# A change to a kernel

A Trainium2 kernel in raw Bass. Each change is traced through the code before it is run; then its result is given, and at the end why.

## The inputs

From the reference program:

~~~python
D_MODEL = 2048
BATCH = 1
SEQ = 256
DEPTH = 1
GRID_W = 64
N_META = 16
EPS = 1e-6
NEG_INF = -1e30
NA_HEADS = 8
NA_HEAD_DIM = 128
NA_WIN_ROWS = 8
NA_WIN_COLS = 16
NA_COL_BLOCK = 16
NA_KEY_COLS = NA_COL_BLOCK + NA_WIN_COLS
MLA_HEADS = 8
MLA_Q_RANK = 512
MLA_KV_RANK = 256
MLA_NOPE_DIM = 128
MLA_ROPE_DIM = 64
MLA_V_DIM = 128
MLA_QK_DIM = MLA_NOPE_DIM + MLA_ROPE_DIM
ROPE_THETA = 10000.0
Q_BLOCK = 128
D_FF = 5632
CONV_W = 3
NA_WIDTH = NA_HEADS * NA_HEAD_DIM
MLA_WIDTH = MLA_HEADS * MLA_V_DIM
D_MIX = NA_WIDTH + MLA_WIDTH
IN_COLS = 3 * NA_WIDTH + MLA_Q_RANK + MLA_KV_RANK + MLA_ROPE_DIM
IN_SPLITS = [NA_WIDTH, 2 * NA_WIDTH, 3 * NA_WIDTH, 3 * NA_WIDTH + MLA_Q_RANK, 3 * NA_WIDTH + MLA_Q_RANK + MLA_KV_RANK]
HEAD_DIM = 128
MOBA_HEADS = 8
MOBA_BLOCK = 256
MOBA_TOPK = 3
MOBA_Q_CHUNK = 32
SB_HEADS = 8
SB_Q_BLOCK = 128
POOL_WINDOWS = (2, 4, 8, 16)
POOL_GROUPS = len(POOL_WINDOWS)
POOL_GROUP = 256
POOL_WIDTH = POOL_GROUP * POOL_GROUPS
N_BRANCH = 3
def setup_inputs(seed=0):
    out = dict(first_inputs(seed))
    for name, value in second_inputs(seed + 1).items():
        if name != "x":
            out[name + "_2"] = value
    return out
def setup_inputs(seed=0):
    import zlib
    import numpy as np
    out = dict(_drawn_inputs(seed))
    spreads = {}
    factors = {'conv_b': 8.0,
     'norm_mix_2': 6.208,
     'norm_ffn_2': 17.829,
     'pool_scale_2': 8.0,
     'norm_final_2': 7.919,
     'rel_bias_2': 4.884}
    for name, (base, spread) in spreads.items():
        noise = np.random.default_rng([zlib.crc32(name.encode()), seed]).standard_normal(out[name].shape)
        drawn = base * np.exp(spread * noise) if base else spread * noise
        out[name] = __import__('jax').numpy.asarray(drawn.astype(out[name].dtype))
    for name, factor in factors.items():
        out[name] = (out[name] * factor).astype(out[name].dtype)
    return out
~~~

## The kernel

This version passes the check below. Parts that the changes do not touch are left out, as marked.

~~~python
from contextlib import ExitStack
import numpy as np
import concourse.bass as bass
from concourse import mybir
F32 = mybir.dt.float32
F32R = mybir.dt.float32r
ACT = mybir.ActivationFunctionType
ALU = mybir.AluOpType
AX_X = mybir.AxisListType.X
P = 128
D = 2048
DB = D // P
META = 16
SEQ = 256
L = META + SEQ
Q0 = META - 2
NQ = L - Q0
QT = 3
QR = NQ // QT
KR = -(-L // 3)
KR2 = L - 2 * KR
LN_EXP = "natural_log_exp_and_others"
HEADS = 8
# ... lines 24 to 27 left out
GRID = 64
ROWS = SEQ // GRID
RPR, RPW = 15, 2 * GRID - 1
ROPE = 64
CQB, CKVB = 4, 2
MLA_QK = 192
# ... lines 34 to 36 left out
GC = 512
# ... lines 38 to 40 left out
CD = DB // 2
CF = FFB // 2
CH = HEADS // 2
VEC_SIZES = dict(mix_g=DB, ffn_g=DB, conv_w=3 * FFB, conv_b=FFB, cq_g=CQB, ckv_g=CKVB, na_q_g=1,
                 na_k_g=1, q_nope_g=1, q_rope_g=1, k_nope_g=1, k_rope_g=1, out_g=DB, mix2_g=DB,
                 ffn2_g=DB, final_g=DB, pool_scale=HEADS)
VEC = {name: sum(list(VEC_SIZES.values())[:i]) for i, name in enumerate(VEC_SIZES)}
NVEC = sum(VEC_SIZES.values())
class At:
    def __init__(self, n=0, g=0):
        self.n, self.g = n, g
    def past(self, chunks, groups):
        return At(self.n + chunks, self.g + groups)
class Turn:
    def __init__(self, at, i, chunks, groups):
        assert chunks % RING == 0
        self.first, self.i, self.chunks, self.groups = at, i, chunks, groups
def chunks_behind(at, j=0):
    return at.n + j if isinstance(at, At) else at.i * at.chunks + (at.first.n + j)
def groups_behind(at, per, j=0):
    return at.g * per + j if isinstance(at, At) else at.i * (at.groups * per) + (at.first.g * per + j)
def shifted(at, chunks, groups):
    if isinstance(at, At):
        return at.past(chunks, groups)
    return Turn(at.first.past(chunks, groups), at.i, at.chunks, at.groups)
# ... lines 66 to 71 left out
def build(nc, hT, wts, vecs, ident, ones, tril, triu, rot, cos_sin, rp, meta_b, na_mask, relT, onehot,
# ... lines 73 to 75 left out
    with ExitStack() as ctx:
        def sb(name, shape, dt=F32):
            return ctx.enter_context(nc.sbuf_tensor(name, shape, dt))
        def sem(name):
            return ctx.enter_context(nc.semaphore(name))
        h = sb("h", [P, DB, L])
        xh = sb("xh", [P, DB, L], F32R)
        xl = sb("xl", [P, DB, L], F32R)
# ... lines 84 to 86 left out
        vec = sb("vec", [P, NVEC])
        ident_s = sb("ident_s", [P, P])
        ones_s = sb("ones_s", [P, P])
        rstd = sb("rstd", [P, L])
        rs_a = sb("rs_a", [P, L])
# ... lines 92 to 99 stand in the diff
        BIG = 90496
        arena = (nc.sbuf_usable_end - BIG) // 32 * 32
        assert nc.sbuf_base <= arena
        def at(name, offset, shape, dt=F32):
            return nc.alloc_sbuf_tensor_at(name, shape, dt, offset=arena + offset)
        qkv = at("qkv", 0, [P, 3 * HEADS, L])
        mixah = at("mixah", 0, [P, HEADS, L], F32R)
        mixal = at("mixal", 8704, [P, HEADS, L], F32R)
# ... lines 108 to 110 left out
        knope = at("knope", 47872, [P, HEADS, L])
        vmla = at("vmla", 56576, [P, HEADS, L])
        qnope = at("qnope", 65280, [P, HEADS, L])
        mixbh = at("mixbh", 65280, [P, HEADS, L], F32R)
        mixbl = at("mixbl", 47872, [P, HEADS, L], F32R)
        T0 = 73984
        sq2 = at("sq2", T0, [P, 2, L])
        qn = at("qn", T0 + 2176, [P, L])
        kn = at("kn", T0 + 3264, [P, L])
        qr = at("qr", T0 + 4352, [ROPE, L])
        kr = at("kr", T0 + 5440, [ROPE, L])
        vc = at("vc", T0 + 6528, [P, L])
        vt = at("vt", T0 + 7616, [P, 3, P])
        sx = at("sx", T0 + 9152, [P, 3, L])
        pt = at("pt", T0 + 12416, [P, 3, NQ])
# ... lines 126 to 132 stand in the diff
        relT_s = at("relT_s", T0 + 6144, [BUCKETS, HEADS])
        bias = at("bias", 26112, [P, 3, L])
        mask_s = at("mask_s", 29376, [P, 3, L])
# ... lines 136 to 161 left out
        acc = ctx.enter_context(nc.psum_tensor("acc", [P, 4, 512], F32))
        aux = ctx.enter_context(nc.psum_tensor("aux", [P, 4, 512], F32))
        cos_s, sin_s, kpe, kpe_sq = (tab[:, k, :] for k in range(4))
# ... lines 165 to 169 left out
        bank_free = sem("bank_free")
# ... lines 171 to 175 left out
        ss_ready, ss_sum, rs_ready = sem("ss_ready"), sem("ss_sum"), sem("rs_ready")
# ... lines 177 to 180 left out
        bias_landed, bias_masked, bias_free = sem("bias_landed"), sem("bias_masked"), sem("bias_free")
        dist_landed, dist_sum, dist_ready, dist_stored = (
            sem("dist_landed"), sem("dist_sum"), sem("dist_ready"), sem("dist_stored"))
        mask_landed, tables_landed = sem("mask_landed"), sem("tables_landed")
        pool_step, pool_ready = sem("pool_step"), sem("pool_ready")
# ... lines 186 to 203 stand in the diff
        AT_KVUP = AT_QUP.past(6, 4)
        AT_QKV = AT_KVUP.past(4, 4)
        AT_OUTB = AT_QKV.past(6 * CD, 6)
# ... lines 207 to 222 left out
        def flat(ap):
            return ap.rearrange("p e n -> p (e n)")
# ... lines 225 to 308 left out
        def _(act):
            def high_part(at, j):
                j += AHEAD
                act.wait_ge(raw_landed[slot_of(at, j)], loads_of_slot(at, j) * 16)
                if not (isinstance(at, At) and at.n + j < RING):
                    act.wait_ge(chunk_used, chunks_behind(at, j - RING + 1))
                act.activation(whi[:, slot_of(at, j), :], raw[:, slot_of(at, j), :], ACT.Copy).then_inc(hi_ready, 1)
# ... lines 316 to 318 left out
            def inv_rms(dst, src, n_features, wait, wait_n, done):
                act.wait_ge(wait, wait_n)
                act.activation(dst, src, ACT.Ln, scale=1.0 / n_features, bias=eps_s[:, 0:1])
                act.drain()
                act.activation(dst, dst, ACT.Exp, scale=-0.5).then_inc(done, 1)
            def residual(at, b0, gain, cols, dst_cols, chunks, first=0):
                high_parts(at, chunks, first)
                for ob in range(4):
                    act.wait_ge(bank_free, groups_behind(at, 4, 4 + ob + 1))
                    if gain is not None:
                        act.activation(xh[:, bass.ds(b0 + ob, 1), dst_cols], h[:, bass.ds(b0 + ob, 1), cols],
                                       ACT.Copy, scale=vec[:, bass.ds(b0 + (VEC[gain] + ob), 1)])\
                            .then_inc(xh_ready, 1)
                n = cols.stop - cols.start
# ... lines 333 to 363 stand in the diff
            high_parts(At(-AHEAD, 0), AHEAD)
            for q in range(4):
# ... lines 366 to 371 left out
                act.activation(quad_b[:, :, :], h[:, 4 * q:4 * q + 4, :], ACT.Square).then_inc(sq_ready, 1)
# ... lines 373 to 375 left out
            def latent(at, k0, blocks, gain):
                act.wait_ge(bank_free, groups_behind(at, 4, 4 + 4))
# ... lines 378 to 380 left out
            latent(AT_CQ, 0, CQB, VEC["cq_g"]).then_inc(lat_hi, 1)
# ... lines 382 to 387 left out
            act.activation(kpe_sq, kpe, ACT.Square).then_inc(lat_hi, 1)
            for g, c in enumerate((2, 2, 1, 1)):
                high_parts(AT_QUP.past(sum((2, 2, 1, 1)[:g]), g), c)
            inv_rms(rs_b[:], aux[:, 3, 0:L], CKVB * P, lat_sum, 2, lat_rs)
            for g in range(4):
# ... lines 393 to 436 stand in the diff
            with act.Fori(1, 4) as i:
                residual(Turn(AT_OUTA, i, CH, 1), i * 4, "ffn_g", slice(Q0, L), slice(Q0, L), CH)
# ... lines 439 to 442 left out
            def ffn(start, turn0, k, before_silu):
                def turn(at, i, first):
# ... lines 445 to 447 left out
                    act.activation(quad_b[:, :, 0:SEQ], quad_b[:, :, 0:SEQ], ACT.Silu).then_inc(silu_out, 1)
                    high_parts(shifted(at, CD, 1), CD, before_silu)
                    act.wait_ge(bank_free, groups_behind(at, 4, 4 + 8))
                    act.activation(acth[:, bass.ds(i * 4, 4), :], quad_a[:, :, 0:SEQ], ACT.Copy).then_inc(act_hi, 1)
# ... lines 452 to 543 left out
        def _(dve):
            def low_part(at, j):
                j += AHEAD
                dve.wait_ge(hi_ready, chunks_behind(at, j + 1))
                dve.tensor_tensor(wlo[:, slot_of(at, j), :], raw[:, slot_of(at, j), :],
                                  whi[:, slot_of(at, j), :].bitcast(F32), ALU.subtract).then_inc(lo_ready, 1)
# ... lines 550 to 557 left out
            def times_rms(at, chunks, dst, cols, scale=None, rows=P):
                scale = rstd if scale is None else scale
                n = cols.stop - cols.start
                for ob in range(4):
                    wait_block(at, chunks, ob)
                    dve.tensor_tensor(dst(ob), acc[0:rows, ob, 0:n], scale[0:rows, cols], ALU.mult)\
                        .then_inc(bank_free, 1)
# ... lines 565 to 570 left out
            def residual(at, b0, chunks, gain, cols, dst_cols, xh0, sq0, scale=None, first=0):
                low_parts(at, chunks, first)
                n = cols.stop - cols.start
                for ob in range(4):
                    wait_block(at, chunks, ob)
                    src = acc[:, ob, 0:n]
                    if scale is not None:
                        dve.tensor_tensor(quad_a[:, ob, 0:n], src, scale[:, 0:n], ALU.mult)
                        dve.drain()
                        src = quad_a[:, ob, 0:n]
                    hb = flat(h[:, bass.ds(b0 + ob, 1), cols])
                    dve.tensor_tensor(hb, src, hb, ALU.add).then_inc(bank_free, 1)
# ... lines 583 to 593 left out
                add_squares(n).then_inc(x_ready, 1)
            def scaled_scores(a, hd, bias=None, bias_ready=None):
# ... lines 596 to 628 stand in the diff
            dve.sem_inc(bank_free, 4)
            dve.sem_inc(eps_ready, 1)
            for a in (MLA, NA, MOBA):
                dve.sem_inc(a.s["done"], 1)
# ... lines 633 to 643 left out
            dve.wait_ge(rs_ready, 1)
# ... lines 645 to 677 left out
            dve.drain()
            dve.tensor_tensor(kpe, kpe, kpe_g, ALU.add)
            for g in range(4):
                at = AT_KVUP.past(g, g)
                low_parts(at, 1)
                if g == 0:
                    dve.wait_ge(lat_rs, 2)
# ... lines 685 to 754 stand in the diff
                         lambda b: i * 4 + (DB + b), i + 5, rs_a)
            dve.memset(quad_a[:, :, NQ:NQ + 1], 0.0)
            def ffn(start, turn0, k, conv):
                c0 = Q0 if conv else META
                nt = L - c0
                def turn(at, i):
                    low_parts(at, CD)
                    dve.wait_ge(rs_ready, k)
                    times_rms(at, CD, lambda ob: (quad_a if conv else quad_b)[:, ob, 0:nt], slice(c0, L))
                    dve.drain()
                    if conv:
                        for tap in range(3):
                            low_part(shifted(at, CD, 1), tap)
                            if tap:
                                dve.drain()
# ... lines 770 to 906 left out
        def _(pe):
            def chunk(at, j, chunks, x_hi, x_lo, n, blocks=4, width=P, row=GC, per_chunk=2):
                slot = slot_of(at, j)
                pe.wait_ge(lo_ready, chunks_behind(at, j + 1))
                for ob in range(blocks):
                    if j == 0:
                        pe.wait_ge(bank_free, groups_behind(at, 4, ob + 1))
                    w = ROPE if blocks < 4 and ob == blocks - 1 else width
                    dst = acc[0:w, ob, 0:n]
                    for t in range(per_chunk):
                        c = t * row + ob * width
                        hi, lo = whi[:, slot, c:c + w], wlo[:, slot, c:c + w]
                        kt = j * per_chunk + t
                        pe.matmul(dst, hi, x_hi(kt), start=kt == 0, stop=False)
                        pe.matmul(dst, hi, x_lo(kt), start=False, stop=False)
                        last = pe.matmul(dst, lo, x_hi(kt), start=False, stop=kt == chunks * per_chunk - 1)
                    if j == chunks - 1 and ob < blocks - 1:
                        last.then_inc(block_done, 1 if ob < blocks - 2 else 5 - blocks)
                last.then_inc(chunk_used, 1)
            def group(at, chunks, *args, waits={}, **kwargs):
                for j in range(chunks):
# ... lines 928 to 936 stand in the diff
                        pe.wait_ge(x_ready, x0 + j // 2 + 1)
                    chunk(at, j, CD, x_hi, x_lo, n)
                    if j == CD - 2:
                        token_sums(x_ready, x0 + 4)
            def transpose_probabilities(a, hd):
# ... lines 942 to 948 stand in the diff
                pe.wait_ge(a.s["ptc"], hd + 1)
# ... lines 950 to 956 stand in the diff
                for kt, k, nk in tiles:
                    last = pe.transpose(aux[0:nk, 3, kt * P:kt * P + P], src[:, k:k + nk], ident_s[:])
                return last
            def x1(t):
                return lambda kt: t[:, kt, :]
            def x2(t):
                return lambda kt: t[:, kt, 0:SEQ]
            def xq(t):
                return lambda kt: t[:, kt, 0:NQ]
# ... lines 966 to 972 left out
            for j in range(CD):
                chunk(AT_CKV, j, CD, x1(xh), x1(xl), L, blocks=3)
                if j == 3:
                    pe.wait_ge(lat_hi, 1)
                    pe.wait_ge(rs_ready, 1)
# ... lines 978 to 990 left out
            pe.matmul(aux[0:ROPE, 2, 0:L], rot_s[:], kpe_g, start=True, stop=True).then_inc(kpe_rot, 1)
            pe.wait_ge(lat_ready, 2)
            for g in range(4):
# ... lines 994 to 1050 stand in the diff
            def ffn(start, c0, c1, n, x0):
                def turn(at, first):
                    xs = (lambda kt: xh[:, kt, c0:c0 + n], lambda kt: xl[:, kt, c0:c0 + n], n)
# ... lines 1054 to 1144 left out
def _chunks(w, c0, c1, rows=2, width=GC):
    part = w[:, c0:c1]
    if c1 - c0 < width:
        part = np.concatenate([part, np.zeros((w.shape[0], width - (c1 - c0)), w.dtype)], axis=1)
    n = w.shape[0] // (rows * P)
    return part.reshape(n, rows, P, width).transpose(0, 2, 1, 3).reshape(n, P, rows * width)
def _layout(inputs):
# ... lines 1152 to 1155 left out
    def groups(w, lo=0, hi=None):
        for c in range(lo, w.shape[1] if hi is None else hi, GC):
            stream.append(_chunks(w, c, c + GC))
    w_in = one["w_in"]
    q_cols = 3 * HEADS * P
# ... lines 1161 to 1164 left out
    rope_cols = q_up[:, :, P:].reshape(-1, HEADS * ROPE)
    for c in range(0, HEADS * ROPE, 4 * ROPE):
        stream.append(_chunks(rope_cols, c, c + 4 * ROPE, rows=4, width=4 * ROPE))
# ... lines 1168 to 1174 stand in the diff
        groups(one["w_gate"], c, c + GC)
        groups(one["w_up"], c, c + GC)
# ... lines 1177 to 1206 left out
        na_q_g=column(f["na_q_g"][0]), na_k_g=column(f["na_k_g"][0]),
        q_nope_g=column(f["mla_q_g"][0, :P]), q_rope_g=column(f["mla_q_g"][0, P:], ROPE),
        k_nope_g=column(f["mla_k_g"][0, :P]), k_rope_g=column(f["mla_k_g"][0, P:], ROPE),
        out_g=np.concatenate([_blocks(f["na_out_g"], HEADS), _blocks(f["mla_out_g"], HEADS)], axis=1),
# ... lines 1211 to 1217 left out
    rows = np.zeros((HEADS, RPR, RPW), rpb.dtype)
# ... lines 1219 to 1225 left out
    half = ROPE // 2
    rot = np.zeros((ROPE, ROPE), f4)
# ... lines 1228 to 1268 left out
~~~

## The check

Each version is built for the chip and then run in the instruction-level simulator with its race detector on. The run must end, and the outputs must be finite and agree with the reference within bounds. A version can fail by a data race, a semaphore race, a deadlock, NaN or inf, wrong values, a read of memory that it has not written, or a refusal by the build. The simulator fills memory that was never written with NaN and refuses most reads of bytes that still belong to an earlier tile.

## Change 1, to the kernel above

~~~diff
--- before.py
+++ after.py
@@ -92,8 +92,8 @@
         rs_b = sb("rs_b", [P, L])
         ss = sb("ss", [P, L])
         small = sb("small", [P, 4, 3])
-        quad_a = sb("quad_a", [P, 4, L])
-        quad_b = sb("quad_b", [P, 4, L])
+        quads = sb("quads", [P, 2, 4, L])
+        quad_a, quad_b = quads[:, 0], quads[:, 1]
         eps_s = sb("eps_s", [P, 1])
         rot_s = sb("rot_s", [ROPE, ROPE])
         tab = sb("tab", [ROPE, 4, L])
@@ -126,7 +126,19 @@
         sqr = at("sqr", T0 + 12416, [ROPE, L])
         qg = at("qg", T0 + 13504, [ROPE, L])
         osq = at("osq", T0 + 14592, [P, NQ])
+        oq = at("oq", T0, [P, 4, NQ])
         mq = at("mq", T0, [P, 3, SEQ])
+        sq2_na = at("sq2_na", 32640, [P, 2, L])
+        qn_na = at("qn_na", 34816, [P, L])
+        kn_na = at("kn_na", 35904, [P, L])
+        vc_na = at("vc_na", 36992, [P, L])
+        osq_na = at("osq_na", 38080, [P, NQ])
+        spare = quads[:].rearrange("p a e n -> p (a e n)")
+        sx_na = spare[:, 0:3 * L].rearrange("p (t n) -> p t n", t=3)
+        pt_na = spare[:, 3 * L:3 * (L + NQ)].rearrange("p (t n) -> p t n", t=3)
+        vt_na = spare[:, 3 * (L + NQ):3 * (L + NQ + P)].rearrange("p (t n) -> p t n", t=3)
+        small_na = spare[:, 3 * (L + NQ + P):3 * (L + NQ + P) + 12].rearrange("p (k t) -> p k t", k=4)
+        ss_na = rs_a
         dist = quad_a[0:HEADS].rearrange("p e n -> p (e n)")[:, 0:DISTS + 1]
         onehot_s = at("onehot_s", T0 + 2048, [BUCKETS, DISTS + 1])
         neg_s = at("neg_s", T0 + 4096, [HEADS, DISTS + 1])
@@ -186,18 +198,19 @@
         yb_hi, gate_out = sem("yb_hi"), sem("gate_out")
         m_sum, m_hi, m_ready = sem("m_sum"), sem("m_hi"), sem("m_ready")
         out_ready, stored = sem("out_ready"), sem("stored")
-        STEPS = ("sq", "sums", "rs", "qk", "vtp", "vt", "scores", "sx", "exp", "p", "pt", "ptc", "ptd", "pv", "out", "done")
+        STEPS = ("sq", "vc", "sums", "rot", "rs", "qk", "vtp", "vt", "scores", "sx", "exp", "p", "pt", "ptc", "ptd", "pv", "out", "done")
         S = {k: {s: sem(f"{k}_{s}") for s in STEPS} for k in ("na", "mla", "moba")}
         SB = {s: sem(f"sb_{s}") for s in ("copy", "z", "v", "zs", "ln", "sp", "cum", "u", "exp", "a", "pv", "out", "done")}
         class Att:
-            def __init__(self, kind, rows, tiles, keys, key_rows, scale):
+            def __init__(self, kind, rows, tiles, keys, key_rows, scale, sx, pt, vt, osq, small, ss):
+                self.sx, self.pt, self.vt, self.osq, self.small, self.ss = sx, pt, vt, osq, small, ss
                 self.kind, self.rows, self.tiles, self.keys, self.scale = kind, rows, tiles, keys, scale
                 self.nq = rows * tiles
                 self.kt = [(k // key_rows, k, min(key_rows, keys - k)) for k in range(0, keys, key_rows)]
                 self.s = S[kind]
-        NA = Att("na", QR, QT, L, KR, float(P) ** -0.5)
-        MLA = Att("mla", QR, QT, L, KR, float(MLA_QK) ** -0.5)
-        MOBA = Att("moba", P, SEQ // P, SEQ, P, float(P) ** -0.5)
+        NA = Att("na", QR, QT, L, KR, float(P) ** -0.5, sx_na, pt_na, vt_na, osq_na, small_na, ss_na)
+        MLA = Att("mla", QR, QT, L, KR, float(MLA_QK) ** -0.5, sx, pt, vt, osq, small, ss)
+        MOBA = Att("moba", P, SEQ // P, SEQ, P, float(P) ** -0.5, sx, pt, vt, osq, small, ss)
         AT_CQ = At()
         AT_CKV = AT_CQ.past(CD, 1)
         AT_QUP = AT_CKV.past(CD, 1)
@@ -333,31 +346,39 @@
                 act.activation(quad_b[:, :, 0:n], h[:, bass.ds(b0, 4), cols], ACT.Square).then_inc(sq_ready, 1)
             def exponentials(a, hd):
                 act.wait_ge(a.s["sx"], hd + 1)
-                src, scale = (aux, a.scale) if a is MLA else (sx, 1.0)
+                src, scale = (aux, a.scale) if a is MLA else (a.sx, 1.0)
                 for t in range(a.tiles):
-                    last = act.activation(sx[0:a.rows, t, 0:a.keys], src[0:a.rows, t, 0:a.keys], ACT.Exp,
-                                          bias=small[0:a.rows, 0, t:t + 1], scale=scale,
-                                          accum_out=small[0:a.rows, 1, t:t + 1])
+                    last = act.activation(a.sx[0:a.rows, t, 0:a.keys], src[0:a.rows, t, 0:a.keys], ACT.Exp,
+                                          bias=a.small[0:a.rows, 0, t:t + 1], scale=scale,
+                                          accum_out=a.small[0:a.rows, 1, t:t + 1])
                 last.then_inc(a.s["exp"], 1)
             def copy_transposed(a, hd):
                 act.wait_ge(a.s["pt"], hd + 1)
                 r = a.kt[0][2]
-                act.activation(pt[0:r, 0:2, 0:a.nq], aux[0:r, 0:2, 0:a.nq], ACT.Copy).then_inc(a.s["ptc"], 1)
+                act.activation(a.pt[0:r, 0:2, 0:a.nq], aux[0:r, 0:2, 0:a.nq], ACT.Copy).then_inc(a.s["ptc"], 1)
             def copy_values_transposed(a):
-                act.activation(flat(vt[0:KR, 0:2, :]), aux[0:KR, 3, 0:2 * P], ACT.Copy)
-                act.activation(vt[0:KR2, 2, :], aux[0:KR2, 3, 2 * P:3 * P], ACT.Copy).then_inc(a.s["vt"], 1)
+                act.activation(flat(a.vt[0:KR, 0:2, :]), aux[0:KR, 3, 0:2 * P], ACT.Copy)
+                act.activation(a.vt[0:KR2, 2, :], aux[0:KR2, 3, 2 * P:3 * P], ACT.Copy).then_inc(a.s["vt"], 1)
             def outputs(a, hd, dst, gain):
                 act.wait_ge(a.s["pv"], hd + 1)
                 act.activation(flat(dst[:, bass.ds(hd, 1), 0:NQ]), aux[:, 3, 0:NQ], ACT.Copy,
                                scale=vec[:, bass.ds(hd + gain, 1)])
-                act.activation(osq[:], aux[:, 3, 0:NQ], ACT.Square).then_inc(a.s["out"], 1)
+                act.activation(a.osq[:], aux[:, 3, 0:NQ], ACT.Square).then_inc(a.s["out"], 1)
             def mla_squares(hd):
                 act.activation(sq2[:, 0, :], flat(qnope[:, bass.ds(hd, 1), :]), ACT.Square)
                 act.activation(sq2[:, 1, :], flat(knope[:, bass.ds(hd, 1), :]), ACT.Square)
+                act.activation(vc[:], flat(vmla[:, bass.ds(hd, 1), :]), ACT.Copy)
+            def mla_rope_squares(hd):
                 act.activation(sqr[:], flat(qrope[:, bass.ds(hd, 1), :]), ACT.Square)
                 act.activation(qg[:], flat(qrope[:, bass.ds(hd, 1), :]), ACT.Copy,
-                               scale=vec[0:ROPE, VEC["q_rope_g"]:VEC["q_rope_g"] + 1])
-                act.activation(vc[:], flat(vmla[:, bass.ds(hd, 1), :]), ACT.Copy).then_inc(MLA.s["sq"], 1)
+                               scale=vec[0:ROPE, VEC["q_rope_g"]:VEC["q_rope_g"] + 1]).then_inc(MLA.s["sq"], 1)
+            def na_squares(hd):
+                act.wait_ge(bank_free, 4 + 4 * (AT_QKV.g + 3 * (hd // 4) + 2))
+                act.activation(sq2_na[:], qkv[:, 0:2 * HEADS, :].rearrange("p (s e) n -> p s e n", e=HEADS)
+                               [:, :, hd, :], ACT.Square).then_inc(NA.s["sq"], 1)
+            def na_values(hd):
+                act.wait_ge(bank_free, 4 + 4 * (AT_QKV.g + 3 * (hd // 4) + 3))
+                act.activation(vc_na[:], qkv[:, 2 * HEADS + hd, :], ACT.Copy).then_inc(NA.s["vc"], 1)
             act.preload_act_table_set(LN_EXP)
             act.wait_ge(vec_landed, 16)
             act.wait_ge(eps_ready, 1)
@@ -393,44 +414,66 @@
                 high_parts(AT_KVUP.past(g, g), 1)
             act.wait_ge(dist_ready, 1)
             act.wait_ge(bank_free, 4 + 4 * AT_QKV.g)
-            with act.Fori(0, 2) as i:
-                at = Turn(AT_QKV, i, 3 * CD, 3)
-                for j in range(3 * CD):
-                    hd, step = i * 4 + j // 6, j % 6
-                    if step == 0:
-                        mla_squares(hd)
-                    high_part(at, j)
-                    if step == 0:
-                        inv_rms(sq2[:], aux[:, 0:2, 0:L], MLA_QK, MLA.s["sums"], hd + 1, MLA.s["rs"])
-                        copy_values_transposed(MLA)
-                    elif step == 3:
-                        exponentials(MLA, hd)
-                    elif step == 4:
-                        copy_transposed(MLA, hd)
-                    elif step == 5:
-                        outputs(MLA, hd, mixbh, VEC["out_g"] + HEADS)
-            def na_squares(hd):
-                act.activation(sq2[:], qkv[:, 0:2 * HEADS, :].rearrange("p (s e) n -> p s e n", e=HEADS)
-                               [:, :, bass.ds(hd, 1), :].rearrange("p s e n -> p s (e n)"), ACT.Square)
-                act.activation(vc[:], flat(qkv[:, bass.ds(hd + 2 * HEADS, 1), :]), ACT.Copy).then_inc(NA.s["sq"], 1)
-            def na_turn(at, i, last):
-                for k in range(2):
-                    hd = i * 2 + k
-                    inv_rms(sq2[:], aux[:, 0:2, 0:L], P, NA.s["sums"], hd + 1, NA.s["rs"])
-                    high_part(at, 2 * k)
-                    exponentials(NA, hd)
-                    act.wait_ge(NA.s["vtp"], hd + 1)
-                    copy_values_transposed(NA)
-                    high_part(at, 2 * k + 1)
-                    copy_transposed(NA, hd)
-                    if not (last and k == 1):
-                        na_squares(hd + 1)
-                    outputs(NA, hd, mixah, VEC["out_g"])
-            na_squares(0)
-            inv_rms(rs_b[:, 0:NQ], aux[:, 3, Q0:L], HEADS * P, ss_sum, 2, rs_ready)
-            with act.Fori(0, 3) as i:
-                na_turn(Turn(AT_OUTB, i, CH, 1), i, False)
-            na_turn(AT_OUTB.past(3 * CH, 3), 3, True)
+            mla_squares(0)
+            for j in range(6 * CD):
+                hd, step = j // 6, j % 6
+                na = hd - 4
+                if step == 0:
+                    if hd:
+                        outputs(MLA, hd - 1, mixbh, VEC["out_g"] + HEADS)
+                    mla_rope_squares(hd)
+                    if na >= 0:
+                        inv_rms(sq2_na[:], aux[:, 0:2, 0:L], P, NA.s["sums"], na + 1, NA.s["rs"])
+                    high_part(AT_QKV, j)
+                    if na >= 0:
+                        na_values(na)
+                elif step == 1:
+                    inv_rms(sq2[:], aux[:, 0:2, 0:L], MLA_QK, MLA.s["sums"], hd + 1, MLA.s["rs"])
+                    copy_values_transposed(MLA)
+                    high_part(AT_QKV, j)
+                elif step == 2:
+                    high_part(AT_QKV, j)
+                    if na >= 0:
+                        act.wait_ge(NA.s["vtp"], na + 1)
+                        copy_values_transposed(NA)
+                        exponentials(NA, na)
+                elif step == 3:
+                    high_part(AT_QKV, j)
+                    exponentials(MLA, hd)
+                elif step == 4:
+                    if na >= 0:
+                        copy_transposed(NA, na)
+                    high_part(AT_QKV, j)
+                    if na >= -1:
+                        na_squares(na + 1)
+                else:
+                    if na >= 0:
+                        outputs(NA, na, mixah, VEC["out_g"])
+                    copy_transposed(MLA, hd)
+                    high_part(AT_QKV, j)
+                    if hd + 1 < HEADS:
+                        mla_squares(hd + 1)
+            for hd in range(4, HEADS):
+                at = AT_OUTB.past((hd - 4) * CH, hd - 4)
+                if hd == 4:
+                    outputs(MLA, HEADS - 1, mixbh, VEC["out_g"] + HEADS)
+                else:
+                    outputs(NA, hd - 1, mixah, VEC["out_g"])
+                inv_rms(sq2_na[:], aux[:, 0:2, 0:L], P, NA.s["sums"], hd + 1, NA.s["rs"])
+                high_part(at, 0)
+                na_values(hd)
+                high_part(at, 1)
+                exponentials(NA, hd)
+                if hd == 4:
+                    inv_rms(rs_b[:, 0:NQ], aux[:, 3, Q0:L], HEADS * P, ss_sum, 2, rs_ready)
+                high_part(at, 2)
+                if hd + 1 < HEADS:
+                    na_squares(hd + 1)
+                act.wait_ge(NA.s["vtp"], hd + 1)
+                copy_values_transposed(NA)
+                copy_transposed(NA, hd)
+                high_part(at, 3)
+            outputs(NA, HEADS - 1, mixah, VEC["out_g"])
             high_parts(AT_OUTA, 2)
             inv_rms(rs_a[:, 0:NQ], aux[:, 3, Q0:L], HEADS * P, ss_sum, 3, rs_ready)
             residual(AT_OUTA, 0, "ffn_g", slice(Q0, L), slice(Q0, L), CH, 2)
@@ -596,33 +639,58 @@
                 R, T, K = a.rows, a.tiles, a.keys
                 dve.wait_ge(a.s["scores"], hd + 1)
                 if bias is None:
-                    dve.tensor_reduce(small[0:R, 3, 0:T], aux[0:R, 0:T, 0:K], AX_X, ALU.max, negate=True)
+                    dve.tensor_reduce(a.small[0:R, 3, 0:T], aux[0:R, 0:T, 0:K], AX_X, ALU.max, negate=True)
                     dve.drain()
-                    dve.tensor_scalar(small[0:R, 0, 0:T], small[0:R, 3, 0:T], a.scale, None, ALU.mult)\
+                    dve.tensor_scalar(a.small[0:R, 0, 0:T], a.small[0:R, 3, 0:T], a.scale, None, ALU.mult)\
                         .then_inc(a.s["sx"], 1)
                     return
                 dve.wait_ge(*bias_ready)
-                dve.scalar_tensor_tensor(sx[0:R, 0:T, 0:K], aux[0:R, 0:T, 0:K], a.scale, bias[0:R, 0:T, 0:K],
+                dve.scalar_tensor_tensor(a.sx[0:R, 0:T, 0:K], aux[0:R, 0:T, 0:K], a.scale, bias[0:R, 0:T, 0:K],
                                          ALU.mult, ALU.add).then_inc(bias_free, 1)
                 dve.drain()
-                dve.tensor_reduce(small[0:R, 0, 0:T], sx[0:R, 0:T, 0:K], AX_X, ALU.max, negate=True)\
+                dve.tensor_reduce(a.small[0:R, 0, 0:T], a.sx[0:R, 0:T, 0:K], AX_X, ALU.max, negate=True)\
                     .then_inc(a.s["sx"], 1)
             def probabilities(a, hd):
                 R, T, K = a.rows, a.tiles, a.keys
                 dve.wait_ge(a.s["exp"], hd + 1)
-                dve.reciprocal(small[0:R, 2, 0:T], small[0:R, 1, 0:T])
+                dve.reciprocal(a.small[0:R, 2, 0:T], a.small[0:R, 1, 0:T])
                 dve.drain()
                 for t in range(T):
-                    last = dve.tensor_scalar(sx[0:R, t, 0:K], sx[0:R, t, 0:K], small[0:R, 2, t:t + 1], None, ALU.mult)
+                    last = dve.tensor_scalar(a.sx[0:R, t, 0:K], a.sx[0:R, t, 0:K], a.small[0:R, 2, t:t + 1], None,
+                                             ALU.mult)
                 last.then_inc(a.s["p"], 1)
             def copy_transposed(a, hd):
                 dve.wait_ge(a.s["pt"], hd + 1)
-                dve.tensor_copy(pt[0:KR2, 2, 0:a.nq], aux[0:KR2, 2, 0:a.nq]).then_inc(a.s["ptd"], 1)
+                dve.tensor_copy(a.pt[0:KR2, 2, 0:a.nq], aux[0:KR2, 2, 0:a.nq]).then_inc(a.s["ptd"], 1)
             def outputs(a, hd, hi, lo, gain):
                 dve.wait_ge(a.s["out"], hd + 1)
                 dve.scalar_tensor_tensor(flat(lo[:, bass.ds(hd, 1), 0:NQ]), aux[:, 3, 0:NQ], vec[:, bass.ds(hd + gain, 1)],
                                          flat(hi[:, bass.ds(hd, 1), 0:NQ]).bitcast(F32), ALU.mult, ALU.subtract)
-                dve.tensor_tensor(ss[:, Q0:L], ss[:, Q0:L], osq[:], ALU.add).then_inc(a.s["done"], 1)
+                dve.tensor_tensor(a.ss[:, Q0:L], a.ss[:, Q0:L], a.osq[:], ALU.add).then_inc(a.s["done"], 1)
+            def mla_rotate(hd):
+                dve.wait_ge(MLA.s["sums"], hd + 1)
+                dve.tensor_tensor(sqr[:], aux[0:ROPE, 2, 0:L], sin_s, ALU.mult).then_inc(MLA.s["rot"], 1)
+                dve.tensor_tensor(qg[:], qg[:], cos_s, ALU.mult)
+            def mla_normed(hd):
+                dve.wait_ge(MLA.s["rs"], hd + 1)
+                dve.scalar_tensor_tensor(qn[:, 0:NQ], flat(qnope[:, bass.ds(hd, 1), Q0:L]),
+                                         vec[:, VEC["q_nope_g"]:VEC["q_nope_g"] + 1], sq2[:, 0, Q0:L],
+                                         ALU.mult, ALU.mult)
+                dve.tensor_tensor(sqr[:], sqr[:], qg[:], ALU.add)
+                dve.scalar_tensor_tensor(kn[:], flat(knope[:, bass.ds(hd, 1), :]),
+                                         vec[:, VEC["k_nope_g"]:VEC["k_nope_g"] + 1], sq2[:, 1, :],
+                                         ALU.mult, ALU.mult)
+                dve.tensor_tensor(kr[:], kpe, sq2[0:ROPE, 1, :], ALU.mult)
+                dve.drain()
+                dve.tensor_tensor(qr[:, 0:NQ], sqr[:, Q0:L], sq2[0:ROPE, 0, Q0:L], ALU.mult)\
+                    .then_inc(MLA.s["qk"], 1)
+            def na_normed(hd):
+                dve.wait_ge(NA.s["rs"], hd + 1)
+                dve.scalar_tensor_tensor(qn_na[:, 0:NQ], qkv[:, hd, Q0:L],
+                                         vec[:, VEC["na_q_g"]:VEC["na_q_g"] + 1], sq2_na[:, 0, Q0:L], ALU.mult, ALU.mult)
+                dve.scalar_tensor_tensor(kn_na[:], qkv[:, HEADS + hd, :],
+                                         vec[:, VEC["na_k_g"]:VEC["na_k_g"] + 1], sq2_na[:, 1, :], ALU.mult, ALU.mult)\
+                    .then_inc(NA.s["qk"], 1)
             dve.memset(eps_s[:], EPS)
             dve.memset(ss[:], 0.0)
             dve.drain()
@@ -685,70 +753,78 @@
                 times_rms(at, 1, lambda ob: (knope if g < 2 else vmla)[:, 4 * (g % 2) + ob, :], slice(0, L), rs_b)
             dve.wait_ge(dist_sum, 1)
             dve.tensor_tensor(dist, aux[0:HEADS, 0, 0:DISTS + 1], neg_s[:], ALU.add).then_inc(dist_ready, 1)
-            with dve.Fori(0, 2) as i:
-                start = Turn(AT_QKV, i, 3 * CD, 3)
-                for j in range(3 * CD):
-                    hd, step = i * 4 + j // 6, j % 6
+            dve.memset(ss_na[:], 0.0)
+            dve.wait_ge(dist_stored, 16)
+            for j in range(6 * CD):
+                hd, step = j // 6, j % 6
+                na = hd - 4
+                def evict_group():
                     if j % CD == CD - 1:
-                        at = shifted(start, j - CD + 1, j // CD)
-                        times_rms(at, CD, lambda ob: flat(qkv[:, bass.ds(i * 12 + (j // CD * 4 + ob), 1), :]), slice(0, L))
-                    if step == 1:
-                        dve.wait_ge(MLA.s["rs"], hd + 1)
-                        dve.scalar_tensor_tensor(qn[:, 0:NQ], flat(qnope[:, bass.ds(hd, 1), Q0:L]),
-                                                 vec[:, VEC["q_nope_g"]:VEC["q_nope_g"] + 1], sq2[:, 0, Q0:L],
-                                                 ALU.mult, ALU.mult)
-                        dve.tensor_tensor(qg[:], qg[:], cos_s, ALU.mult)
-                        dve.tensor_tensor(sqr[:], aux[0:ROPE, 2, 0:L], sin_s, ALU.mult)
-                        dve.scalar_tensor_tensor(kn[:], flat(knope[:, bass.ds(hd, 1), :]),
-                                                 vec[:, VEC["k_nope_g"]:VEC["k_nope_g"] + 1], sq2[:, 1, :],
-                                                 ALU.mult, ALU.mult)
-                        dve.tensor_tensor(kr[:], kpe, sq2[0:ROPE, 1, :], ALU.mult)
-                        dve.drain()
-                        dve.tensor_tensor(sqr[:], sqr[:], qg[:], ALU.add)
-                        dve.drain()
-                        dve.tensor_tensor(qr[:, 0:NQ], sqr[:, Q0:L], sq2[0:ROPE, 0, Q0:L], ALU.mult)\
-                            .then_inc(MLA.s["qk"], 1)
-                    low_part(start, j)
-                    if step == 2:
-                        scaled_scores(MLA, hd)
-                    elif step == 3:
-                        probabilities(MLA, hd)
-                    elif step == 4:
-                        copy_transposed(MLA, hd)
-                    elif step == 5:
-                        outputs(MLA, hd, mixbh, mixbl, VEC["out_g"] + HEADS)
-            dve.drain()
-            dve.sem_inc(ss_ready, 1)
-            dve.wait_ge(rs_ready, 2)
-            dve.memset(ss[:], 0.0)
-            dve.wait_ge(dist_stored, 16)
-            with dve.Fori(0, 4) as i:
-                at = Turn(AT_OUTB, i, CH, 1)
-                for k in range(2):
-                    hd = i * 2 + k
-                    dve.wait_ge(NA.s["rs"], hd + 1)
-                    dve.scalar_tensor_tensor(qn[:, 0:NQ], flat(qkv[:, bass.ds(hd, 1), Q0:L]),
-                                             vec[:, VEC["na_q_g"]:VEC["na_q_g"] + 1], sq2[:, 0, Q0:L], ALU.mult, ALU.mult)
-                    dve.scalar_tensor_tensor(kn[:], flat(qkv[:, bass.ds(hd + HEADS, 1), :]),
-                                             vec[:, VEC["na_k_g"]:VEC["na_k_g"] + 1], sq2[:, 1, :], ALU.mult, ALU.mult)\
-                        .then_inc(NA.s["qk"], 1)
-                    low_part(at, 2 * k)
-                    scaled_scores(NA, hd, bias, (bias_masked, hd + 1))
-                    probabilities(NA, hd)
-                    low_part(at, 2 * k + 1)
-                    copy_transposed(NA, hd)
-                    outputs(NA, hd, mixah, mixal, VEC["out_g"])
+                        half, part = divmod(j // CD, 3)
+                        times_rms(AT_QKV.past(j - CD + 1, j // CD), CD,
+                                  lambda ob: qkv[:, part * HEADS + 4 * half + ob, :], slice(0, L))
+                if step == 0:
+                    if hd:
+                        outputs(MLA, hd - 1, mixbh, mixbl, VEC["out_g"] + HEADS)
+                    low_part(AT_QKV, j)
+                    if na >= 0:
+                        na_normed(na)
+                elif step == 1:
+                    mla_rotate(hd)
+                    low_part(AT_QKV, j)
+                    evict_group()
+                    mla_normed(hd)
+                elif step == 2:
+                    if na >= 0:
+                        scaled_scores(NA, na, bias, (bias_masked, na + 1))
+                    low_part(AT_QKV, j)
+                elif step == 3:
+                    if na >= 0:
+                        probabilities(NA, na)
+                    scaled_scores(MLA, hd)
+                    low_part(AT_QKV, j)
+                    evict_group()
+                elif step == 4:
+                    if na >= 0:
+                        copy_transposed(NA, na)
+                    probabilities(MLA, hd)
+                    low_part(AT_QKV, j)
+                else:
+                    copy_transposed(MLA, hd)
+                    if na >= 0:
+                        outputs(NA, na, mixah, mixal, VEC["out_g"])
+                    low_part(AT_QKV, j)
+                    evict_group()
+            for hd in range(4, HEADS):
+                at = AT_OUTB.past((hd - 4) * CH, hd - 4)
+                if hd == 4:
+                    outputs(MLA, HEADS - 1, mixbh, mixbl, VEC["out_g"] + HEADS)
+                    dve.drain()
+                    dve.sem_inc(ss_ready, 1)
+                else:
+                    outputs(NA, hd - 1, mixah, mixal, VEC["out_g"])
+                na_normed(hd)
+                low_part(at, 0)
+                scaled_scores(NA, hd, bias, (bias_masked, hd + 1))
+                low_part(at, 1)
+                probabilities(NA, hd)
+                low_part(at, 2)
+                copy_transposed(NA, hd)
+                low_part(at, 3)
+                if hd == 4:
+                    dve.wait_ge(rs_ready, 2)
+                    dve.memset(ss[:], 0.0)
                 for ob in range(4):
                     wait_block(at, CH, ob)
-                    dve.tensor_tensor(quad_a[:, ob, 0:NQ], acc[:, ob, 0:NQ], rs_b[:, 0:NQ], ALU.mult).then_inc(bank_free, 1)
+                    dve.tensor_tensor(oq[:, ob, :], acc[:, ob, 0:NQ], rs_b[:, 0:NQ], ALU.mult).then_inc(bank_free, 1)
                 dve.drain()
-                hq = h[:, bass.ds(i * 4, 4), Q0:L]
-                dve.tensor_tensor(hq, hq, quad_a[:, :, 0:NQ], ALU.add)
+                hq = h[:, 4 * (hd - 4):4 * (hd - 3), Q0:L]
+                dve.tensor_tensor(hq, hq, oq[:], ALU.add)
+            outputs(NA, HEADS - 1, mixah, mixal, VEC["out_g"])
             dve.drain()
             dve.sem_inc(ss_ready, 1)
             low_parts(AT_OUTA, 2)
             dve.wait_ge(rs_ready, 3)
-            dve.memset(ss[:], 0.0)
             residual(AT_OUTA, 0, CH, "ffn_g", slice(Q0, L), slice(Q0, L), lambda b: DB + b, 5, rs_a, 2)
             with dve.Fori(1, 4) as i:
                 residual(Turn(AT_OUTA, i, CH, 1), i * 4, CH, "ffn_g", slice(Q0, L), slice(Q0, L),
@@ -928,9 +1004,9 @@
                     if j in waits:
                         pe.wait_ge(*waits[j])
                     chunk(at, j, chunks, *args, **kwargs)
-            def token_sums(wait, n_wait):
+            def token_sums(wait, n_wait, of=ss):
                 pe.wait_ge(wait, n_wait)
-                pe.matmul(aux[:, 3, 0:L], ones_s[:], ss[:], start=True, stop=True).then_inc(ss_sum, 1)
+                pe.matmul(aux[:, 3, 0:L], ones_s[:], of[:], start=True, stop=True).then_inc(ss_sum, 1)
             def norm_in_first_group(at, x_hi, x_lo, n, x0):
                 for j in range(CD):
                     if j % 2 == 0:
@@ -942,7 +1018,7 @@
                 pe.wait_ge(a.s["p"], hd + 1)
                 for t in range(a.tiles):
                     for kt, k, nk in a.kt:
-                        last = pe.transpose(aux[0:nk, kt, t * a.rows:(t + 1) * a.rows], sx[0:a.rows, t, k:k + nk],
+                        last = pe.transpose(aux[0:nk, kt, t * a.rows:(t + 1) * a.rows], a.sx[0:a.rows, t, k:k + nk],
                                             ident_s[0:a.rows, 0:a.rows])
                 last.then_inc(a.s["pt"], 1)
             def weigh_values(a, hd):
@@ -950,7 +1026,7 @@
                 if len(a.kt) > 2:
                     pe.wait_ge(a.s["ptd"], hd + 1)
                 for kt, k, nk in a.kt:
-                    last = pe.matmul(aux[:, 3, 0:a.nq], vt[0:nk, kt, :], pt[0:nk, kt, 0:a.nq], start=kt == 0,
+                    last = pe.matmul(aux[:, 3, 0:a.nq], a.vt[0:nk, kt, :], a.pt[0:nk, kt, 0:a.nq], start=kt == 0,
                                      stop=kt == len(a.kt) - 1)
                 last.then_inc(a.s["pv"], 1)
             def transpose_values(src, tiles):
@@ -994,57 +1070,88 @@
                 group(AT_KVUP.past(g, g), 1, lambda kt: lath[:, CQB + kt, :], lambda kt: latl[:, CQB + kt, :], L)
             pe.wait_ge(dist_landed, 48)
             pe.matmul(aux[0:HEADS, 0, 0:DISTS + 1], relT_s[:], onehot_s[:], start=True, stop=True).then_inc(dist_sum, 1)
-            with pe.Fori(0, 2) as i:
-                start = Turn(AT_QKV, i, 3 * CD, 3)
-                for j in range(3 * CD):
-                    chunk(shifted(start, j // CD * CD, j // CD), j % CD, CD, x1(xh), x1(xl), L)
-                    hd, step = i * 4 + j // 6, j % 6
-                    if step == 0:
-                        pe.wait_ge(MLA.s["sq"], hd + 1)
-                        pe.wait_ge(MLA.s["done"], hd + 1)
-                        for k in range(2):
-                            pe.matmul(aux[:, k, 0:L], ones_s[:], sq2[:, k, :], start=True, stop=False)
-                        transpose_values(vc, MLA.kt)
-                        for k in range(2):
-                            pe.matmul(aux[:, k, 0:L], ones_s[0:ROPE, :], sqr[:] if k == 0 else kpe_sq, start=False, stop=True)
-                        pe.matmul(aux[0:ROPE, 2, 0:L], rot_s[:], qg[:], start=True, stop=True)\
-                            .then_inc(MLA.s["sums"], 1)
-                    elif step == 2:
-                        pe.wait_ge(MLA.s["qk"], hd + 1)
-                        for t in range(QT):
-                            pe.matmul(aux[0:QR, t, 0:L], qn[:, t * QR:(t + 1) * QR], kn[:], start=True, stop=False)
-                        for t in range(QT):
-                            last = pe.matmul(aux[0:QR, t, 0:L], qr[:, t * QR:(t + 1) * QR], kr[:], start=False, stop=True)
-                        last.then_inc(MLA.s["scores"], 1)
-                    elif step == 4:
-                        transpose_probabilities(MLA, hd)
-                    elif step == 5:
-                        weigh_values(MLA, hd)
-            token_sums(ss_ready, 1)
-            with pe.Fori(0, 4) as i:
-                at = Turn(AT_OUTB, i, CH, 1)
+            def mla_sums(hd):
+                pe.wait_ge(MLA.s["sq"], hd + 1)
+                pe.wait_ge(MLA.s["done"], hd + 1)
                 for k in range(2):
-                    hd = i * 2 + k
-                    pe.wait_ge(NA.s["sq"], hd + 1)
-                    for s in range(2):
-                        last = pe.matmul(aux[:, s, 0:L], ones_s[:], sq2[:, s, :], start=True, stop=True)
-                    last.then_inc(NA.s["sums"], 1)
-                    chunk(at, 2 * k, CH, xq(mixbh), xq(mixbl), NQ)
-                    pe.wait_ge(NA.s["qk"], hd + 1)
-                    for t in range(QT):
-                        last = pe.matmul(aux[0:QR, t, 0:L], qn[:, t * QR:(t + 1) * QR], kn[:], start=True, stop=True)
-                    last.then_inc(NA.s["scores"], 1)
-                    pe.wait_ge(NA.s["done"], hd + 1)
-                    if k == 0:
+                    pe.matmul(aux[:, k, 0:L], ones_s[:], sq2[:, k, :], start=True, stop=False)
+                transpose_values(vc, MLA.kt)
+                for k in range(2):
+                    pe.matmul(aux[:, k, 0:L], ones_s[0:ROPE, :], sqr[:] if k == 0 else kpe_sq, start=False, stop=True)
+                pe.matmul(aux[0:ROPE, 2, 0:L], rot_s[:], qg[:], start=True, stop=True).then_inc(MLA.s["sums"], 1)
+            def mla_scores(hd):
+                pe.wait_ge(MLA.s["qk"], hd + 1)
+                for t in range(QT):
+                    pe.matmul(aux[0:QR, t, 0:L], qn[:, t * QR:(t + 1) * QR], kn[:], start=True, stop=False)
+                for t in range(QT):
+                    last = pe.matmul(aux[0:QR, t, 0:L], qr[:, t * QR:(t + 1) * QR], kr[:], start=False, stop=True)
+                last.then_inc(MLA.s["scores"], 1)
+            def na_sums(hd):
+                pe.wait_ge(NA.s["sq"], hd + 1)
+                for s in range(2):
+                    last = pe.matmul(aux[:, s, 0:L], ones_s[:], sq2_na[:, s, :], start=True, stop=True)
+                last.then_inc(NA.s["sums"], 1)
+            def na_scores(hd):
+                pe.wait_ge(NA.s["qk"], hd + 1)
+                for t in range(QT):
+                    last = pe.matmul(aux[0:QR, t, 0:L], qn_na[:, t * QR:(t + 1) * QR], kn_na[:], start=True, stop=True)
+                last.then_inc(NA.s["scores"], 1)
+            def na_values(hd):
+                pe.wait_ge(NA.s["vc"], hd + 1)
+                pe.wait_ge(NA.s["done"], hd + 1)
+                transpose_values(vc_na, NA.kt).then_inc(NA.s["vtp"], 1)
+            for j in range(6 * CD):
+                chunk(AT_QKV.past(j // CD * CD, j // CD), j % CD, CD, x1(xh), x1(xl), L)
+                hd, step = j // 6, j % 6
+                na = hd - 4
+                if step == 0:
+                    if na >= 0:
+                        pe.wait_ge(NA.s["rs"], na + 1)
+                    mla_sums(hd)
+                elif step == 1 and na >= 0:
+                    pe.wait_ge(MLA.s["rs"], hd + 1)
+                    pe.wait_ge(MLA.s["rot"], hd + 1)
+                    na_scores(na)
+                    pe.wait_ge(MLA.s["vt"], hd + 1)
+                    na_values(na)
+                elif step == 2:
+                    if na >= 0:
+                        pe.wait_ge(NA.s["sx"], na + 1)
+                    mla_scores(hd)
+                elif step == 3 and na >= 0:
+                    pe.wait_ge(MLA.s["exp"], hd + 1)
+                    transpose_probabilities(NA, na)
+                elif step == 4:
+                    if na >= 0:
+                        weigh_values(NA, na)
+                    transpose_probabilities(MLA, hd)
+                elif step == 5:
+                    if na >= 0:
+                        pe.wait_ge(NA.s["done"], na + 2)
+                    weigh_values(MLA, hd)
+                    if na >= -1:
+                        na_sums(na + 1)
+            for hd in range(4, HEADS):
+                at = AT_OUTB.past((hd - 4) * CH, hd - 4)
+                for j in range(CH):
+                    chunk(at, j, CH, xq(mixbh), xq(mixbl), NQ)
+                    if j == 0:
+                        na_scores(hd)
+                        pe.wait_ge(MLA.s["done"], HEADS + 1)
+                    elif j == 1 and hd == 4:
+                        token_sums(ss_ready, 1)
+                    elif j == 2:
                         pe.wait_ge(rs_ready, 2)
-                    transpose_values(vc, NA.kt).then_inc(NA.s["vtp"], 1)
-                    chunk(at, 2 * k + 1, CH, xq(mixbh), xq(mixbl), NQ)
-                    transpose_probabilities(NA, hd)
-                    weigh_values(NA, hd)
+                        na_values(hd)
+                        transpose_probabilities(NA, hd)
+                    elif j == 3:
+                        weigh_values(NA, hd)
+                        if hd + 1 < HEADS:
+                            na_sums(hd + 1)
             for j in range(CH):
                 pe.wait_ge(NA.s["done"], 2 * j + 3)
                 if j == 2:
-                    token_sums(ss_ready, 2)
+                    token_sums(ss_ready, 2, ss_na)
                 chunk(AT_OUTA, j, CH, xq(mixah), xq(mixal), NQ)
             with pe.Fori(1, 4) as i:
                 group(Turn(AT_OUTA, i, CH, 1), CH, xq(mixah), xq(mixal), NQ)
@@ -1168,7 +1275,9 @@
     kv_up = one["w_kv_up"].reshape(-1, HEADS, 2, P)
     groups(kv_up[:, :, 0].reshape(-1, HEADS * P))
     groups(kv_up[:, :, 1].reshape(-1, HEADS * P))
-    groups(w_in, 0, q_cols)
+    for c in range(0, HEADS * P, GC):
+        for part in range(3):
+            groups(w_in, part * HEADS * P + c, part * HEADS * P + c + GC)
     groups(one["w_out"][HEADS * P:])
     groups(one["w_out"][:HEADS * P])
     for c in range(0, FF, GC):
~~~

### Trace

1. The diff, hunk by hunk.
 - `quads` [P,2,4,L] replaces `quad_a` and `quad_b`, which become views.
 - New views: `oq` at T0, the `*_na` tiles at 32640 to 39112, `sx_na`/`pt_na`/`vt_na`/`small_na` inside `quads`, and `ss_na = rs_a`.
 - Semaphores `vc` and `rot` are added to each kind, six more in all. `Att` carries its own buffers.
 - ACT: MLA squares are split in two, and NA squares and values wait on `bank_free`. The QKV loop is unrolled over 48 chunks with NA heads 0 to 3 interleaved. NA heads 4 to 7 run beside OUTB.
 - DVE: `mla_rotate`, `mla_normed`, `na_normed`, `evict_group`; the `ss` memset and the `dist_stored` wait move.
 - PE: matching order over aux banks 0 to 3; `token_sums` gets `of`.
 - Layout: the QKV weight groups become q0,k0,v0,q1,k1,v1.

2. Sizes. L=272 and NQ=258. `sq2_na` 2176 B ends at 34816, `qn_na` at 35904, `kn_na` at 36992, `vc_na` at 38080, `osq_na` (1032 B) at 39112. `bias` and `mask_s` end at 32640. The tile before `knope` (47872) is declared in left-out lines, so that neighbour cannot be read. In `quads` (2176 words) the cuts are 816, 1590, 1974 and 1986, all inside. `oq` takes 4128 B and covers `sq2`, `qn` and part of `kn`, whose last MLA use precedes MLA head 7's output.

3. Do groups and semaphores agree with the layout? Group `j//8` gives half,part = 0,0 / 0,1 / 0,2 / 1,0 / 1,1 / 1,2, the order of the new `groups` calls. `na_squares(0)` waits for 4+4*(g+2), the q and k groups of half 0. `na_squares(4)` at j=46 waits for +5, and k1 is evicted at j=39. `na_values(4)` waits for +6, evicted at j=47 before DVE leaves the loop. The counts agree.

4. Aux banks, head 3 into head 4 (na=0). PE step 5 runs `weigh_values(MLA,3)` after ptc and ptd, so banks 0 to 2 are free, then `na_sums(0)` in banks 0 and 1. At step 0 `pe.wait_ge(NA.s["rs"], 1)` covers ACT's read, and `mla_sums(4)` waits MLA done 5 = 1+4 heads, covering bank 3. At step 1 the waits rs 5, rot 5 and vt 5 release banks 0,1, then 2, then 3 before `na_scores(0)` and `na_values(0)`.

5. Steps 2 to 5. NA.sx 1 releases the NA scores before `mla_scores(4)`. MLA.exp 5 implies sx and releases banks 0 to 2 for the NA transposes. `weigh_values(NA,0)` waits ptc and ptd, then MLA transposes reuse banks 0 to 2. NA.done 2 covers bank 3 before `weigh_values(MLA,4)`. The last head, 7, repeats this with na=3 and done 5. No bank has two users.

6. OUTB, hd=4. `na_scores(4)` follows NA.qk 5, itself after rs 5. MLA.done 9 guards bank 3 and mixb heads 6 and 7. `token_sums(ss_ready, 1)` follows, and rs_ready 2 precedes `na_values(4)`. For hd=5 to 7 NA.done hd+1 guards bank 3. OUTA chunk j waits 2j+3, so chunk 3 waits 9 = 1+8. `ss_na` is summed after ss_ready 2, and ACT overwrites `rs_a` only after ss_sum 3.

7. Can the queues block each other? The values of AHEAD and RING are left out. At step 3 ACT's `high_part` comes before `exponentials(MLA)`, and PE's chunk 3 comes before its wait on exp, so even a demand for chunk j itself is met. At step 5 `outputs(NA)` needs pv from PE step 4, whose inputs ptc, ptd and MLA p come from step 4 of ACT and DVE. In OUTB `copy_transposed` waits pt, given after chunk 2, while chunk 3 was split earlier. No cycle appears in the printed lines. The engine that stores `dist` and loads `bias` is left out, so the earlier `dist_stored` wait cannot be fully checked.

8. Overlays in T0. `sqr`, `qg` and `osq` share bytes with `pt`. `mla_rope_squares(hd)` runs after `outputs(MLA, hd-1)`, which waits pv, so PE has read `pt`. `mla_squares(hd+1)` rewrites `sq2` and `vc` at step 5, after qk, scores, sx and exp. In `quads`, `dist` is guarded by `dve.wait_ge(dist_stored, 16)`. OUTA reuses the area after NA head 7's out.

9. Same-engine dependences on DVE. The old block wrote `qg` and `sqr`, then `dve.drain()`, then `tensor_tensor(sqr, sqr, qg)`, then drained again. The new `mla_rotate` writes `sqr` and `qg` with no drain. Then `low_part` runs, then perhaps `evict_group`, then `mla_normed` waits MLA.rs, issues `qn`, and issues `dve.tensor_tensor(sqr[:], sqr[:], qg[:], ALU.add)`. The only drain comes after that add.

10. Does a wait close it? MLA.rs comes from ACT's `inv_rms`, which waits only MLA.sums, the same PE increment that releases `mla_rotate`. ACT never waits for `rot`. PE does, only for na>=0, and its later increments are not waited for before the add. For head 0, PE does not wait `rot` at all. The `qg` product carries no increment. `low_part` increments `lo_ready`, but the wait inside it is on `hi_ready`, issued before that increment. `evict_group` at j=7 waits for a chunk whose low part was already made. So no semaphore orders write before read on any of the eight heads.

11. Does distance close it? The Trainium skill's VectorE page says the per-op DRAIN does not make a same-engine read-after-write safe, and that a semaphore or one intervening DVE op removed the stale read in its measurements. Two ops intervene here, so silicon would probably return right numbers. That is an observation about timing, while the race detector judges ordering. The conv code in `ffn` keeps `dve.drain()` between taps even with a `low_part` between them. The skill does not say how the detector treats intervening ops.

12. Other same-engine pairs. The `oq` products are drained before the `hq` add. `ss_na` additions have the drain of `scaled_scores` between them. `qkv` evictions precede `na_normed` by several drains, and for hd=4 by the drain before `sem_inc(ss_ready)`. `qr` follows a drain. ACT keeps its drain between Ln and Exp. Only the `sqr`/`qg` pair is bare.

13. Weighing. Banks, counts, overlays and layout hold together in the printed lines. The one open edge is the removed drain between `mla_rotate` and the add in `mla_normed`, met at MLA head 0. A strict detector should report a race on `sqr` or `qg`. If it accepts intervening instructions, the version should pass. The forecast leans to a data race, with real uncertainty.

Verdict before the run: it fails with a data race (chance of passing: 42 in 100).

### Result

The version failed with a data race.

~~~text
RaceCondition: Single-core race (core 0)
READ(sqr_69) without proper synchronization with prior op WRITE(sqr_69) which is DVE instruction #115, but this READ is only synchronized with DVE instructions through #112.
Prior Instruction I-3227 : DVE TensorTensor wait:S[mla_sums]>=1 out=[dt.float32@sqr_69_set:[[272, 64], [1, 272]]] in=[dt.float32@aux_set+1024:[[2048, 64], [1, 272]], dt.float32@tab_set+272:[[1088, 64], [1, 272]]] op=AluOpType.mult  update:S[mla_rot]++1
Current Instruction I-3233 : DVE TensorTensor out=[dt.float32@sqr_69_set:[[272, 64], [1, 272]]] in=[dt.float32@sqr_69_set:[[272, 64], [1, 272]], dt.float32@qg_70_set:[[272, 64], [1, 272]]] op=AluOpType.add 
~~~

## Trying a fix

Steps 9 and 10 found this fault. The write, DVE #115, is the `sqr` product in `mla_rotate(0)`, as its `update:S[mla_rot]` shows. The read, I-3233, is the `sqr`/`qg` add in `mla_normed(0)`, ordered only through #112. A drain before the add covers both operands.

~~~diff
--- before.py
+++ after.py
@@ -677,4 +677,5 @@
                                          vec[:, VEC["q_nope_g"]:VEC["q_nope_g"] + 1], sq2[:, 0, Q0:L],
                                          ALU.mult, ALU.mult)
+                dve.drain()
                 dve.tensor_tensor(sqr[:], sqr[:], qg[:], ALU.add)
                 dve.scalar_tensor_tensor(kn[:], flat(knope[:, bass.ds(hd, 1), :]),
~~~

The drain stands after both products of `mla_rotate` and before the add that reads them, on every head, and the later drain still orders the sum before `qr`. It touches no semaphore count, buffer or PSUM bank, so it adds no wait between engines. The risk is a second fault hidden behind this early stop, in the NA overlap or in a left-out line. The printed bank guards and overlays hold on a recount, so a pass is likely. Chance of passing: 82 in 100.

The patched version passed the check.

The run confirms that ordering the `sqr` and `qg` products before the add clears the race; the patched version was not run on a chip. It cures the fault and keeps the split and the interleaving. A drain at the end of `mla_rotate` would also stand between both products and the add; that variant was not run.

## Why change 1 failed

The rule comes from the message: a DVE read needs synchronization with the earlier DVE write, and program order alone does not give it. Before the change a `dve.drain()` stood between both products and the add.

On a chip, the VectorE page of the Trainium skill warns that its per-op DRAIN does not make such a read safe, but measured that one intervening DVE op removed the stale read. Three stand between here, so likely only the checker objects (not run).

The trace in hindsight. The forecast was right. Step 9 decided it by finding the lost drain, and step 10 by showing that `rs` comes from `sums` and not from `rot`. Step 11 says "Two ops intervene here". That holds for `qg` only; for `sqr`, the reported operand, three stand between: the `qg` product, the `low_part` subtraction and `qn`. At j=7 and j=31 the four evictions make it seven.

The result settles step 11's doubt: the checker does not accept intervening ops as order. The patched version, with one drain added, bears out step 12's "Only the `sqr`/`qg` pair is bare" as far as the check sees. Step 7 rested on the unprinted AHEAD and RING and on the left-out engine that stores `dist`; step 2 left the neighbour below `knope` open. The pass shows no fault there.

To carry over. When a block on VectorE is split or reordered, check for every value that a later VectorE instruction reads that a drain, or a wait reached through an increment of the writer or of a later VectorE compute instruction (not a bare `sem_inc`), still stands between; a wait for another engine's increment that was released by an earlier event, or unrelated ops in between, does not satisfy the race detector.
